# A change to a kernel

A Trainium2 kernel in Tile for eight cores. Each change is traced through the code before it is run; then its result is given, and at the end why.

## The inputs

From the reference program:

~~~python
D_MODEL = 2048
BATCH = 1
SEQ = 256
DEPTH = 2
CHUNK = 64
Q_BLOCK = 128
N_A = DEPTH // 2
N_B = DEPTH - N_A
PLE_DIM = 256
RMS_EPS = 1e-6
NEG_INF = -1e30
SB_HEAD_DIM = 128
SB_HEADS = D_MODEL // SB_HEAD_DIM
SB_WIDTH = SB_HEADS * SB_HEAD_DIM
QK_NOPE_DIM = 128
QK_ROPE_DIM = 64
V_HEAD_DIM = 128
MLA_HEADS = D_MODEL // V_HEAD_DIM
Q_LORA_RANK = D_MODEL // 4
KV_LORA_RANK = D_MODEL // 4
MLA_WIDTH = MLA_HEADS * V_HEAD_DIM
QK_HEAD_DIM = QK_NOPE_DIM + QK_ROPE_DIM
ROPE_THETA = 10000.0
DEPTH_2 = 1
MIX_WIDTH = D_MODEL
ATTN_WIDTH = MIX_WIDTH // 2
CONV_WIDTH = MIX_WIDTH - ATTN_WIDTH
N_HEADS = 8
HEAD_DIM = ATTN_WIDTH // N_HEADS
QK_DIM = HEAD_DIM // 2
CONV_K = 3
D_FF = ((8 * D_MODEL + 3 * 256 - 1) // (3 * 256)) * 256
N_BUCKETS = 32
MAX_DISTANCE = 128
NORM_EPS = 1e-6
SUBLN_EPS = 1e-5
IN_COLS = 3 * ATTN_WIDTH + 3 * CONV_WIDTH
_drawn_inputs = setup_float32
def setup_float32(seed=0):
    out = dict(first_inputs(seed))
    for name, value in second_inputs(seed + 1).items():
        if name != "x":
            out[name + "_2"] = value
    return out
def setup_float32(seed=0):
    import zlib
    import numpy as np
    out = dict(_drawn_inputs(seed))
    spreads = {}
    factors = {'lambda_q2_2': 8.0,
     'lambda_k2_2': 8.0,
     'subln_gain_2': 31.068,
     'conv_norm_gain_2': 22.538,
     'norm_ffn_post_2': 2.675,
     'lambda_q1_2': 64.0,
     'lambda_k1_2': 8.0}
    for name, (base, spread) in spreads.items():
        noise = np.random.default_rng([zlib.crc32(name.encode()), seed]).standard_normal(out[name].shape)
        drawn = base * np.exp(spread * noise) if base else spread * noise
        out[name] = __import__('jax').numpy.asarray(drawn.astype(out[name].dtype))
    for name, factor in factors.items():
        out[name] = (out[name] * factor).astype(out[name].dtype)
    return out
def setup_inputs():
    return {k: jnp.asarray(v).astype(jnp.bfloat16) for k, v in setup_float32(0).items()}
~~~

## The kernel

This version passes the check below. Parts that the changes do not touch are left out, as marked.

~~~python
import math
import ml_dtypes
import numpy as np
import concourse.bass as bass
from concourse import mybir
BF = mybir.dt.bfloat16
F32 = mybir.dt.float32
ALU = mybir.AluOpType
ACT = mybir.ActivationFunctionType
AX = mybir.AxisListType
ALL8 = ("core_a", "core_b", "hbm")
GROUPS = [list(range(8))]
NEG = -1e30
D = 2048
T = 256
EPS = 1e-6
def input_shard_spec():
    c3 = (None, None, ALL8)
    return {
        "norm_post": (None, ALL8),
        "w_out_a": c3,
        "w_uq": c3,
        "w_out_b": c3,
        "w_uk": (None, ALL8),
        "w_uv": (None, ALL8),
        "w_ple_proj": c3,
# ... lines 27 to 36 left out
def bucket(n):
    if n < 16:
        return n
    v = 16 + int(math.log(n / 16.0) / math.log(8.0) * 16 + 1e-9)
    return min(v, 31)
def const_tables():
# ... lines 43 to 57 left out
    cos, sin = np.cos(ang), np.sin(ang)
    cf = np.concatenate([np.concatenate([cos] * 4, axis=0), np.concatenate([-sin, sin, -sin, sin], axis=0)], axis=1)
    sel = np.zeros((8, 2 * 128))
    sel[0:4, 0:128] = 1.0 / 512
# ... lines 62 to 64 left out
    pt[4:8, :, 1] = 1.0
    return ident.astype(bf), cb, oh.astype(bf), cf.astype(np.float32), sel.astype(bf), pt
class InOrder:
    def __init__(self, tc, engine):
        self.tc, self.engine = tc, engine
    def __getattr__(self, name):
        call = getattr(self.engine, name)
        def ordered(*args, **how):
            return self.tc.keep_in_program_order(call(*args, **how))
        return ordered
class PoolOrder:
    def __init__(self, tc):
        self.tc, self.last = tc, None
    def run(self, call, ins=lambda r: r):
        if self.last is None:
            r = call()
        else:
            with self.tc.issue_after(self.last.ins):
                r = call()
        self.last = ins(r)
        return r
    def tensor_tensor(self, *args):
        return self.run(lambda: self.tc.nc.gpsimd.tensor_tensor(*args))
class Exchange:
    def __init__(self, tc, outs, sems, pool):
        self.pool = pool
        self.ctx = tc.collective(replica_groups=GROUPS, shared_outs=outs, sems=sems)
        self.cc = self.ctx.__enter__()
        self.n = 0
    def send(self, dst, src, **how):
        sem = self.cc.sems[self.n]
        self.n += 1
        inc = self.pool.run(lambda: self.cc.remote_dma_broadcast_einops(dst, src, remote_sem=sem, **how), lambda _: self.cc.last_trigger)
        self.cc.wait_inc(sem, inc, acquire=[dst])
    def close(self):
        self.ctx.__exit__(None, None, None)
def kernel(tc, ins, outs):
    from contextlib import ExitStack
    with ExitStack() as es:
        body(tc, tc.nc, ins, outs, es)
HALF = "R p f -> S p R f"
ROW = "R p f -> S (R p) f"
def body(tc, nc, ins, outs, es):
    G, SY = nc.gpsimd, nc.sync
    V, S, PE = [InOrder(tc, e) for e in (nc.vector, nc.scalar, nc.tensor)]
    PO = PoolOrder(tc)
    def load(out, in_, **how):
        tc.keep_in_program_order(SY.dma_start(out=out, in_=in_, **how))
    cst = es.enter_context(tc.sbuf_pool(name="cst", bufs=1))
# ... lines 114 to 119 left out
    def ps(shape=(128, 256), dt=F32):
        return psp.tile(list(shape), dt, tag="ps", name="ps")
    def t1k(dt=F32, tag="t1k", bufs=8):
        return tmp.tile([128, 256], dt, tag=tag, name=tag, bufs=bufs)
    def b1k(tag, bufs=3):
        return t1k(BF, tag, bufs)
# ... lines 126 to 128 left out
    oh_d = nc.inline_tensor(oh_np, name="oh_tab")
    cf_d = nc.inline_tensor(cf_np, name="cf_tab")
    sel_d = nc.inline_tensor(sel_np, name="sel_tab")
    pt_d = nc.inline_tensor(pt_np, name="pt_tab")
    def vec(ap):
        return ap.rearrange("(c p) -> c p", p=128)
    def wview(ap):
        return ap.rearrange("(c p) n -> p c n", p=128)
    xr = wp.tile([128, 2, D], BF, tag="w", name="xr")
    xv = ins["x"][0].rearrange("(b p) n -> p b n", p=128)
    def load_x(eng, i):
        return eng.dma_start(out=xr[:, :, i * 512:(i + 1) * 512], in_=xv[:, :, i * 512:(i + 1) * 512])
    idt = cst.tile([128, 128], BF, name="idt")
    gra = cst.tile([16, 128], BF, name="gra")
# ... lines 143 to 150 left out
    pid = SY.partition_id()
    pid4 = SY.snap(pid % 4)
    low = SY.snap(1 - pid // 4)
    high = SY.snap(pid // 4)
    def wtile(name):
        return wp.tile([128, 16, 256], BF, tag="w", name=name)
    def load_cols(name, view, n=8, t=None, lo=0, hi=None):
        t = wtile(name) if t is None else t
        step = 16 // n
        for i in range(lo, n if hi is None else hi):
            load(out=t[:, i * step:(i + 1) * step, :], in_=view[:, i * step:(i + 1) * step, :])
        return t
    wia = wview(ins["w_in_a"][0])
    def load_a(name, o):
        return load_cols(name, wia[:, :, bass.ds(pid * 256 + o * D, 256)], 4)
    wk, wq = load_a("wk", 1), load_a("wq", 0)
    cb = cst.tile([128, 6, 128], BF, name="cb")
    cbv = cb_d[:, :].rearrange("p (k n) -> p k n", n=128)
    load(out=cb[:, 0:2], in_=cbv[:, 0:2])
    neg_u, mask_a, mask_b, anti, dup64, same32b = [cb[:, i, :] for i in range(6)]
    wg, wv = load_a("wg", 3), load_a("wv", 2)
    off = {}
    nrow = 0
    wz = cst.tile([128, 256], BF, name="wz")
    V.memset(wz[:], 0.0)
    gr = cst.tile([128, 128], BF, name="gr")
    V.memset(gr[:], 0.0)
    def rows(name, ap, n, eng=G):
        nonlocal nrow
        eng.dma_start(out=gr[nrow:nrow + n, :], in_=ap)
        off[name] = nrow
        nrow += n
# ... lines 183 to 189 left out
    rows("ffnpre", vec(ins["norm_ffn_pre_2"][0]), 16)
    rows("ffnown", vec(ins["norm_ffn_pre_2"][0])[bass.ds(pid * 2, 2), :], 2, SY)
    rows("kvnown", vec(ins["kv_norm"][:])[bass.ds(pid * 2, 2), :], 2, SY)
    rows("convw", ins["conv_w_2"][0], 3)
    rows("convg", vec(ins["conv_norm_gain_2"][0]), 1)
    rows("subln", vec(ins["subln_gain_2"][0]), 1)
    rows("qln", vec(ins["q_latent_norm"][0])[bass.ds(pid4, 1), :], 1, SY)
    rows("kvln", vec(ins["kv_latent_norm"][:])[bass.ds(pid4, 1), :], 1, SY)
    ptt = cst.tile([128, 2], F32, name="ptt")
    load(out=ptt[:], in_=pt_d[bass.ds(pid, 1), :, :].rearrange("o p k -> (o p) k"))
    sel = cst.tile([8, 256], BF, name="sel")
    G.dma_start(out=sel[:], in_=sel_d[:, :])
    selq, selkv = sel[:, 0:128], sel[:, 128:256]
    lamr = act.tile([128, 4, 64], BF, name="lamr")
    for i, nm in enumerate(("lambda_q1_2", "lambda_k1_2", "lambda_q2_2", "lambda_k2_2")):
        G.dma_start(out=lamr[:, i, :], in_=ins[nm][0].partition_broadcast(128))
    oh = act.tile([32, 384], BF, name="oh")
    G.dma_start(out=oh[:], in_=oh_d[:, :])
    rb = act.tile([32, 1], BF, name="rb")
    G.dma_start(out=rb[:], in_=ins["rel_bias_2"][:, :])
    xo = act.tile([128, 2, 256], BF, name="xo")
    load(out=xo[:], in_=ins["x"][0].rearrange("(b p) n -> p b n", p=128)[:, :, bass.ds(pid * 256, 256)])
    pr = act.tile([128, 2, 2, 256], BF, name="pr")
    load(out=pr[:], in_=ins["p"][:, 0].rearrange("d (b p) n -> p d b n", p=128))
    wpp = act.tile([128, 2, 2, 256], BF, name="wpp")
    load(out=wpp[:], in_=ins["w_ple_proj"][:, :, :].rearrange("d (c p) n -> p d c n", p=128))
    woa = load_cols("woa", wview(ins["w_out_a"][0]))
    wpg0 = load_cols("wpg0", wview(ins["w_ple_gate"][0]), 8, None, 0, 4)
    LNQ_A, LNQ_B, LNQ_2 = -0.5 * math.log(128.0), -0.5 * math.log(192.0), -0.5 * math.log(64.0)
    cs = cst.tile([128, 8], F32, name="cs")
    for i, val in enumerate((EPS, 1e-5, LNQ_A, LNQ_B, LNQ_2)):
        V.memset(cs[:, i:i + 1], val)
    ones = cst.tile([128, 128], BF, name="ones")
    V.memset(ones[:], 1.0)
    neg_1 = cst.tile([128, 128], BF, name="neg_1")
    V.memset(neg_1[:], -1.0)
    ones128 = cst.tile([128, 128], BF, name="ones128")
    V.memset(ones128[:], 1.0 / 128)
    sel2048 = cst.tile([8, 128], BF, name="sel2048")
    V.memset(sel2048[:], 1.0 / 2048)
    sel1024 = cst.tile([8, 128], BF, name="sel1024")
    V.memset(sel1024[:], 1.0 / 1024)
    identf = cst.tile([128, 128], F32, name="identf")
    V.tensor_copy(identf[:], ident)
    def rsqrt(dst, src, scale=1.0, eps=0, ln_scale=None, power=-0.5):
        t = tmp.tile(list(src.shape), F32, tag="ln%d" % src.shape[-1], name="ln", bufs=3)
        S.activation(t[:], src, ACT.Ln, bias=cs[0:src.shape[0], eps:eps + 1], scale=scale)
        bias = 0.0 if ln_scale is None else cs[0:src.shape[0], ln_scale:ln_scale + 1]
        S.activation(dst, t[:], ACT.Exp, scale=power, bias=bias)
        return t
    def rsqrt0(dst, src):
        t = tmp.tile(list(src.shape), F32, tag="ln%d" % src.shape[-1], name="ln", bufs=3)
        S.activation(t[:], src, ACT.Ln)
        S.activation(dst, t[:], ACT.Exp, scale=-0.5)
        return t
    EXP_LN, EXP_TANH = "natural_log_exp_and_others", "exp_and_others"
    def sigmoid(dst, src):
        t = t1k(F32, "sgm", 3)
        n = src.shape[0]
        S.activation(t[0:n, :], src, ACT.Exp, scale=-1.0)
        S.activation(t[0:n, :], t[0:n, :], ACT.Ln, bias=1.0)
        S.activation(dst, t[0:n, :], ACT.Exp, scale=-1.0)
    scr = cst.tile([128, 16], BF, name="scr")
    ngate = 0
    def gate(ap):
        nonlocal ngate
        load(out=scr[0:1, ngate:ngate + 1], in_=ap)
        ngate += 1
    wrm = psw.tile([128, 512], F32, name="wrm")
    def warm(n):
        for _ in range(n):
            PE.matmul(wrm[:, 0:256], lhsT=wz[:, 0:128], rhs=wz[:], start=True, stop=True)
    xT = agp.tile([128, 16, 256], BF, tag="ag", name="xT")
    xg = agp.tile([128, 16, 256], BF, tag="ag", name="xg")
    ssq8 = act.tile([128, 2, 4], F32, name="ssq8")
    ssq = act.tile([128, 2], F32, name="ssq")
    junk = agp.tile([128, 2, 512], BF, tag="ag", name="junk")
    gpre0 = cst.tile([128, 16], F32, name="gpre0")
    warm(11)
    def transpose_x(q):
        pt = ps((128, 4, 256), BF)
        for c in range(4):
            for b in range(2):
                PE.transpose(pt[:, c, b * 128:(b + 1) * 128], xr[:, b, (4 * q + c) * 128:(4 * q + c + 1) * 128], ident)
        return pt
    def take_x(q, pt):
        if q == 1:
            for c in range(4):
                S.activation(xg[:, 4 * q + c, :], pt[:, c, :], ACT.Identity, scale=gpre0[:, 4 * q + c:4 * q + c + 1])
        else:
            V.tensor_tensor(xg[:, 4 * q:4 * q + 4, :], pt[:], gpre0[:, 4 * q:4 * q + 4].unsqueeze(2).to_broadcast([128, 4, 256]), ALU.mult)
        for b in range(2):
            S.activation(junk[:, b, :], xr[:, b, q * 512:(q + 1) * 512], ACT.Square, accum_out=ssq8[:, b, q:q + 1])
    def k_part(q):
        for h in range(2):
            for c in range(4 * q, 4 * q + 4):
                PE.matmul(pks[h][:], lhsT=wk[:, c, h * 128:(h + 1) * 128], rhs=xg[:, c, :], start=c == 0, stop=c == 15)
# ... lines 287 to 299 left out
    rt_a = act.tile([128, 2], F32, name="rt_a")
    V.tensor_reduce(ssq[:], ssq8[:], AX.X, ALU.add)
    lnt_a = rsqrt(rt_a[:], ssq[:], 1.0 / D)
    rt_ab = act.tile([128, 2], BF, name="rt_ab")
# ... lines 304 to 306 left out
    def mm(p, lhsTs, rhss, start=True, stop=True):
        n = len(lhsTs)
        for i in range(n):
            PE.matmul(p, lhsT=lhsTs[i], rhs=rhss[i], start=start and i == 0, stop=stop and i == n - 1)
    def cols(w, m, n=128):
        return [w[:, c, m * 128:m * 128 + n] for c in range(16)]
# ... lines 313 to 318 left out
    r_a = act.tile([128, 256], F32, name="r_a", tag="rx", bufs=2)
    V.tensor_copy(r_a[:], prb[:])
    rq_a = act.tile([128, 256], F32, name="rq_a", tag="rx", bufs=2)
    V.tensor_scalar(rq_a[:], prb[:], 128.0 ** -0.5, None, ALU.mult)
    mm(pqs[1][:], cols(wq, 1), xgs)
    kT = act.tile([128, 2, 256], BF, name="kT", tag="bk")
    qT = act.tile([128, 2, 256], BF, name="qT", tag="bq")
# ... lines 326 to 329 left out
    r_ah = act.tile([128, 256], F32, name="r_ah", tag="rr", bufs=4)
    V.tensor_scalar(r_ah[:], r_a[:], 0.5, None, ALU.mult)
    zs, wts = [], []
    def z_scores(h):
# ... lines 334 to 338 left out
        na = tmp.tile([128, 384], F32, tag="na", name="na")
# ... lines 340 to 342 left out
        sp = tmp.tile([128, 384], BF, tag="sp", name="sp")
        V.scalar_tensor_tensor(sp[:], z[:], 0.0, na[:], ALU.max, ALU.add)
        zs.append((z, sp))
    def weights(h):
        z, sp = zs[h]
        PE.matmul(z[:, 0:256], lhsT=neg_u, rhs=sp[:, 0:256], start=False, stop=False, skip_group_check=True)
        PE.matmul(z[:, 128:256], lhsT=neg_1[:], rhs=sp[:, 256:384], start=False, stop=True, skip_group_check=True)
        PE.matmul(z[:, 256:384], lhsT=neg_u, rhs=sp[:, 256:384], start=False, stop=True, skip_group_check=True)
        wT = tmp.tile([128, 384], BF, tag="wT", name="wT")
        S.activation(wT[:], z[:], ACT.Exp)
        wts.append(wT)
    vA = act.tile([128, 2, 256], BF, name="vA", tag="bv")
    def v_a(b):
        p = ps()
        mm(p[:], [xg[:, c, b * 128:(b + 1) * 128] for c in range(16)], [wv[:, c, :] for c in range(16)])
        S.activation(vA[:, b, :], p[:], ACT.Identity, scale=rt_a[:, b:b + 1])
    gss = [t1k(), t1k()]
    sgs = [t1k(), t1k()]
    def silu_tanh(m, p):
        V.tensor_tensor(gss[m][:], p[:], r_ah[:], ALU.mult)
        S.activation(sgs[m][:], gss[m][:], ACT.Tanh)
    def silu_mult(m):
        V.scalar_tensor_tensor(sgs[m][:], sgs[m][:], 1.0, gss[m][:], ALU.add, ALU.mult)
    z_scores(0)
    pgs_ = [ps()]
    mm(pgs_[0][:], cols(wg, 0)[0:5], xgs[0:5], stop=False)
    z_scores(1)
    mm(pgs_[0][:], cols(wg, 0)[5:16], xgs[5:16], start=False)
    weights(0)
    S.preload_act_table_set(EXP_TANH)
    silu_tanh(0, pgs_[0])
    v_a(0)
    weights(1)
    v_a(1)
    PE.matmul(wrm[:, 256:384], lhsT=gr[:], rhs=ident, start=True, stop=True)
    gn = cst.tile([128, 128], F32, name="gn")
    V.tensor_copy(gn[:], wrm[:, 256:384])
    silu_mult(0)
    def gain(name, n=1, i=0):
        return gn[:, off[name] + i:off[name] + i + n]
    def pv_out(p, v, w, h0, n=128):
        PE.matmul(p[:, 0:256], lhsT=v[:, 0, h0:h0 + n], rhs=w[:, 0:256], start=True, stop=False, skip_group_check=True)
        PE.matmul(p[:, 128:256], lhsT=v[:, 1, h0:h0 + n], rhs=w[:, 256:384], start=False, stop=True, skip_group_check=True)
    def ag_tile(name):
        return agp.tile([128, 2, 8, 256], BF, tag="ag", name=name)
    def st_tile(name):
        return act.tile([8, 256], BF, name=name, tag="st", bufs=2)
    pxo = ps((128, 2, 256), BF)
    for m in range(2):
        for b in range(2):
            PE.transpose(pxo[:, m, b * 128:(b + 1) * 128], xo[:, b, m * 128:(m + 1) * 128], ident)
    x_own = act.tile([128, 2, 256], F32, name="x_own", tag="res", bufs=2)
    S.copy(x_own[:], pxo[:])
    def ple_transpose(d, copy=True):
        pT = act.tile([128, 2, 256], BF, name=f"pT{d}", tag="pT")
        pp = ps((128, 2, 256), BF)
        for c in range(2):
            for b in range(2):
                PE.transpose(pp[:, c, b * 128:(b + 1) * 128], pr[:, d, b, c * 128:(c + 1) * 128], ident)
        if copy:
            S.copy(pT[:], pp[:])
        return pT, pp
    oAll = ag_tile("oAll")
    ex = Exchange(tc, [oAll[:]], 2, PO)
    oA = act.tile([128, 2, 256], BF, name="oA", tag="bo")
    pgs_.append(ps())
    mm(pgs_[1][:], cols(wg, 1)[0:5], xgs[0:5], stop=False)
    pos = [ps(), ps()]
    for h in range(2):
        pv_out(pos[h], vA, wts[h], h * 128)
    mm(pgs_[1][:], cols(wg, 1)[5:16], xgs[5:16], start=False)
    pT0, pp0 = ple_transpose(0, False)
    V.tensor_tensor(oA[:, 0, :], pos[0][:], sgs[0][:], ALU.mult)
    ex.send(oAll[:, 0], oA[:, 0], repeat=HALF)
    silu_tanh(1, pgs_[1])
    V.tensor_tensor(gss[1][:], pos[1][:], gss[1][:], ALU.mult)
    V.scalar_tensor_tensor(oA[:, 1, :], sgs[1][:], 1.0, gss[1][:], ALU.add, ALU.mult)
    ex.send(oAll[:, 1], oA[:, 1], repeat=HALF)
    ex.close()
    S.copy(pT0[:], pp0[:])
    gate(oA[0:1, 1, 0:1])
    cf = cst.tile([128, 512], F32, name="cf")
    load(out=cf[:], in_=cf_d[:, :])
    wkr = act.tile([128, 2, 128], BF, name="wkr", tag="k2")
    load(out=wkr[:, :, 0:64], in_=wview(ins["w_dkv"][:, :])[:, bass.ds(pid * 2, 2), 512:576])
    load_cols("wpg0", wview(ins["w_ple_gate"][0]), 8, wpg0, 4)
    wc = wp.tile([128, 16, 128], BF, tag="w", name="wc")
    wcv = (wview(ins["w_in_b"][0]), wview(ins["w_dkv"][:, :]))
    def load_wc(k):
        for i in range(4):
            load(out=wc[:, 4 * i:4 * i + 4], in_=wcv[k][:, 4 * i:4 * i + 4, bass.ds(pid4 * 128, 128)], cond=(low, high)[k])
    load(out=cb[:, 2:6], in_=cbv[:, 2:6])
    gb = cst.tile([128, 6, 16], BF, name="gb")
    gC = cst.tile([128, 1], F32, name="gC")
    gmix = cst.tile([128, 2], F32, name="gmix")
    gsub = cst.tile([128, 1], F32, name="gsub")
    nlam = act.tile([128, 1], F32, name="nlam")
    def gain_constants():
        tg = tmp.tile([128, 16], F32, tag="tg", name="tg")
        V.tensor_scalar(tg[:], gain("pre1", 16), ptt[:, 0:1], None, ALU.mult)
        V.scalar_tensor_tensor(gb[:, 0], gain("kvn", 16), ptt[:, 1:2], tg[:], ALU.mult, ALU.add)
        for i, nm in enumerate(("kvn", "pre1", "mixpre", "ffnpre")):
            V.tensor_copy(gb[:, 1 + i], gain(nm, 16))
        V.tensor_scalar(gC[:], gain("qln"), ptt[:, 0:1], None, ALU.mult)
        V.scalar_tensor_tensor(gC[:], gain("kvln"), ptt[:, 1:2], gC[:], ALU.mult, ALU.add)
        V.tensor_tensor(gmix[:], gain("mixpost", 2), gain("ffnown", 2), ALU.mult)
        V.tensor_scalar(gsub[:], gain("subln"), 0.8, None, ALU.mult)
    dcw = cst.tile([128, 3, 128], BF, name="dcw")
    def lambda_constant():
        for k in range(3):
            V.tensor_scalar(dcw[:, k], ident, gain("convw", 1, k), None, ALU.mult)
        lam = act.tile([128, 2], F32, name="lam")
        lp = tmp.tile([128, 2, 64], F32, tag="lp", name="lp", bufs=1)
        V.tensor_tensor(lp[:], lamr[:, 0:4:2, :], lamr[:, 1:4:2, :], ALU.mult)
        V.tensor_reduce(lam[:], lp[:], AX.X, ALU.add)
        S.activation(lam[:], lam[:], ACT.Exp)
        V.tensor_tensor(nlam[:], lam[:, 1:2], lam[:, 0:1], ALU.subtract)
        V.tensor_scalar(nlam[:], nlam[:], -0.2, None, ALU.add)
    def scale_w(w, i, n, eng=V):
        eng.tensor_tensor(w, w, gb[:, i].unsqueeze(2).to_broadcast([128, 16, n]), ALU.mult)
    def chunks(allt, j):
        return [allt[:, j, rr, :] for rr in range(8)]
    def wcols(w, j, m, n=128):
        return [w[:, 2 * rr + j, m * 128:m * 128 + n] for rr in range(8)]
    def ple_proj(d, pT):
        hp = act.tile([128, 2, 256], F32, name=f"hpp{d}", tag="hpp", bufs=2)
        for m in range(2):
            p = ps()
            mm(p[:], [wpp[:, d, c, m * 128:(m + 1) * 128] for c in range(2)], [pT[:, c, :] for c in range(2)])
            S.activation(hp[:, m], p[:], ACT.Copy, scale=0.5)
        return hp
    def pre_gate(y, wpg, rhss, m):
        p = []
        def part(lo, hi, copy=True):
            if lo == 0:
                p.append(ps())
            mm(p[0][:], cols(wpg, m)[lo:hi], rhss[lo:hi], start=lo == 0, stop=hi == 16)
            if hi == 16 and copy:
                S.copy(y[:, m], p[0][:])
            return p[0]
        return part
    S.preload_act_table_set(EXP_LN)
    ypre = act.tile([128, 2, 256], F32, name="ypre0", tag="ypre")
    pre_a = [pre_gate(ypre, wpg0, xTs, m) for m in range(2)]
    pre_a[0](0, 8)
    hpp = ple_proj(0, pT0)
    gain_constants()
    def row_mm(sqs):
        p = ps((1, 256))
        for i, sq in enumerate(sqs):
            PE.matmul(p[:], lhsT=ones[:, 0:1], rhs=sq, start=i == 0, stop=i == len(sqs) - 1)
        return p
    def row_stat(sqs, name):
        p = row_mm(sqs)
        row = act.tile([1, 256], BF, name=name, tag="row", bufs=2)
        S.copy(row[:], p[:])
        return row
    def sum_bc(st, sel_):
        p = ps()
        PE.matmul(p[:], lhsT=sel_, rhs=st[:], start=True, stop=True)
        return p
    def rbc_of(st, sel_, name, ln_scale=None):
        p = sum_bc(st, sel_)
        r = act.tile([128, 256], F32, name=name, tag="rr", bufs=4)
        t = rsqrt(r[:], p[:], ln_scale=ln_scale)
        return r, t
    def rtok_of(st, sel_, name):
        p = ps((128, 2))
        for b in range(2):
            PE.matmul(p[:, b:b + 1], lhsT=st[:, b * 128:(b + 1) * 128], rhs=sel_[:, 0:1], start=True, stop=True)
        r = act.tile([128, 2], F32, name=name)
        rsqrt(r[:], p[:])
        return r
    def out_proj(oall, wo, post, tagname, fill):
        goAll = ag_tile(tagname + "go")
        st = st_tile(tagname + "st1")
        ex = Exchange(tc, [goAll[:], st[:]], 3, PO)
        p = [ps(), ps()]
        for m in range(2):
            mm(p[m][:], wcols(wo, 0, m), chunks(oall, 0), stop=False)
        go = act.tile([128, 2, 256], BF, name="go", tag="go")
        sqs = []
        for m in range(2):
            mm(p[m][:], wcols(wo, 1, m), chunks(oall, 1), start=False)
            sq = b1k("sq")
            V.tensor_scalar(go[:, m, :], p[m][:], gain(post, 1, m), None, ALU.mult)
            if m == 0:
                ex.send(goAll[:, m], go[:, m], repeat=HALF)
            S.activation(sq[:], p[m][:], ACT.Square)
            sqs.append(sq[:])
        fill(0)
        row = row_stat(sqs, tagname + "row1")
        ex.send(st[:], row[:], repeat=ROW)
        ex.send(goAll[:, 1], go[:, 1], repeat=HALF)
        ex.close()
        fill(1)
        return go, goAll, st, sqs[1]
    def gate_stage(go, goAll, st, wpg, ys, hp, x_in, tagname, fill, late=None, part=None):
        xAll = ag_tile(tagname + "xAll")
        st2 = st_tile(tagname + "st2")
        ex = Exchange(tc, [xAll[:], st2[:]] + ([part[1][:]] if part else []), 4 if part else 3, PO)
        py = [ps(), ps()]
        mm(py[0][:], wcols(wpg, 0, 0), chunks(goAll, 0), stop=False)
# ... lines 546 to 553 left out
        r = act.tile([128, 256], F32, name=tagname + "r1", tag="rr", bufs=4)
        rsqrt(r[:], psum[:])
        S.preload_act_table_set(EXP_TANH)
        xb = act.tile([128, 2, 256], BF, name=tagname + "xb", tag="xb")
        xn = act.tile([128, 2, 256], F32, name=tagname + "xn", tag="res", bufs=2)
        sqs = []
        x1 = [t1k(F32, "x1", 2) for _ in range(2)]
        for m in range(2):
            PO.tensor_tensor(x1[m][:], go[:, m], r[:], ALU.mult)
            PO.tensor_tensor(x1[m][:], x1[m][:], x_in[:, m], ALU.add)
        t, sig = [t1k(), t1k()], [t1k(), t1k()]
        def gate_in(m, step):
            if step == 0:
                V.tensor_tensor(t[m][:], py[m][:], r[:], ALU.mult)
            else:
                V.tensor_tensor(t[m][:], t[m][:], ys[m], ALU.add)
                S.activation(sig[m][:], t[m][:], ACT.Tanh, scale=0.5)
        def gate_out(m, step):
            if step == 0:
                V.scalar_tensor_tensor(t[m][:], sig[m][:], 1.0, hp[:, m], ALU.add, ALU.mult)
            else:
                V.tensor_tensor(xb[:, m], t[m][:], x1[m][:], ALU.add)
                ex.send(xAll[:, m], xb[:, m], repeat=HALF)
        gate_in(0, 0)
        gate_in(0, 1)
        gate_out(0, 0)
        gate_out(0, 1)
        gate_in(1, 0)
        gate_in(1, 1)
        fill(0)
        gate_out(1, 0)
        gate_out(1, 1)
        for m in range(2):
            sq = b1k("sq")
            S.activation(sq[:], xb[:, m], ACT.Square)
            sqs.append(sq[:])
        if part:
            scale_wc(0, V)
            scale_wc(1, PO)
            pp_ = ps()
            mm(pp_[:], [part[0][:, m, :] for m in range(2)], [xb[:, m] for m in range(2)])
        row = row_stat(sqs, tagname + "row2")
        ex.send(st2[:], row[:], repeat=ROW)
        if part:
            pb_ = b1k("kab", 1)
            V.tensor_copy(pb_[:], pp_[:])
            ex.send(part[1][:], pb_[:], repeat=HALF)
        ex.close()
        for m in range(2):
            V.tensor_tensor(xn[:, m], t[m][:], x1[m][:], ALU.add)
        fill(1)
        fill(2)
        return xn, xAll, st2, sqs[1]
    bm = act.tile([128, 256], BF, name="bm")
    rv = act.tile([1, 384], BF, name="rv")
    V.memset(rv[:, 256:384], NEG)
    rv_d = nc.dram_tensor("rv_scratch", [1, 384], BF)
    def rel_bias():
        pb = ps((1, 384))
        PE.matmul(pb[:], lhsT=rb[:], rhs=oh[:], start=True, stop=True)
        S.copy(rv[:, 0:256], pb[:, 0:256])
    def rel_bias_store():
        S.dma_start(out=rv_d[:, :], in_=rv[:])
    def rel_bias_back():
        row = rv_d[:, :]
        S.dma_start(out=bm[:], in_=bass.AP(row.tensor, row.offset, [[1, 128], [1, 256]]))
    def fill_a(part):
        if part == 0:
            pre_a[0](8, 11)
        else:
            pre_a[0](11, 16)
            pre_a[1](0, 5)
    def scale_wc(j, eng):
        w = wc[:].rearrange("p (r j) n -> p j r n", j=2)[:, j]
        eng.tensor_tensor(w, w, gb[:, 0].rearrange("p (r j) -> p j r", j=2)[:, j].unsqueeze(2).to_broadcast([128, 8, 128]), ALU.mult)
    hps = [hpp, None]
    go, goAll, st, row = out_proj(oAll, woa, "post0", "a", fill_a)
    gate(row[0:1, 0:1])
    load_wc(0)
    vgb = wview(ins["w_in_b"][0])[:, :, bass.ds(512 + pid * 256, 256)]
    wgb = wtile("wgb")
    krAll = wp.tile([128, 8, 256], BF, tag="w", name="krAll")
    wuq = act.tile([128, 4, 2, 192], BF, name="wuq", tag="wuq")
    for i in range(4):
        load(out=wuq[:, i], in_=ins["w_uq"][0][i * 128:(i + 1) * 128, :].rearrange("p (h n) -> p h n", h=2))
    load_cols("wgb", vgb, 4, wgb, 0, 2)
    load_wc(1)
    cos_t, sin_t = cf[:, 0:256], cf[:, 256:512]
    wqr = act.tile([128, 4, 2, 128], BF, name="wqr")
    wuk = act.tile([128, 4, 256], BF, name="wuk", tag="wuk")
    wuv = act.tile([128, 4, 256], BF, name="wuv", tag="wuv")
    wob = wtile("wob")
    wpg1 = wtile("wpg1")
    win2 = wview(ins["w_in_2"][0])
    w2 = [wtile(f"w2_{k}") for k in range(3)]
    def load2(blocks, lo=0, hi=4):
        for b in blocks:
            for i in range(lo, hi):
                load(out=w2[b // 2][:, 4 * i:4 * i + 4, (b % 2) * 128:(b % 2) * 128 + 128], in_=win2[:, 4 * i:4 * i + 4, bass.ds(pid * 128 + b * 1024, 128)])
    def scale2(b, eng=V, lo=0, n=16):
        w = w2[b // 2][:, lo:lo + n, (b % 2) * 128:(b % 2) * 128 + 128]
        eng.tensor_tensor(w, w, gb[:, 3, lo:lo + n].unsqueeze(2).to_broadcast([128, n, 128]), ALU.mult)
    ys_a = [ypre[:, 0], None]
    def late_a(part):
        if part == 0:
            pre_a[1](5, 10)
        else:
            ys_a[1] = pre_a[1](10, 16, False)[:]
            rope_weights()
    def rope_weights():
        V.tensor_tensor(wkr[:, :, 0:64], wkr[:, :, 0:64], gain("kvnown", 2).unsqueeze(2).to_broadcast([128, 2, 64]), ALU.mult)
        for i in range(2):
            V.tensor_copy(wkr[:, :, 64 + i * 32:96 + i * 32], wkr[:, :, (i ^ 1) * 32:(i ^ 1) * 32 + 32])
    def fill_ga(part):
        if part == 0:
            hps.extend(ple_transpose(1, False))
            warm(14)
        elif part == 1:
            S.copy(hps[2][:], hps[3][:])
    x2, x2All, st2, row2 = gate_stage(go, goAll, st, wpg0, ys_a, hpp, x_own, "a", fill_ga, late_a, (wkr, krAll))
    hpp1 = hps[1]
    gate(row2[0:1, 0:1])
    load(out=wuk[:], in_=wview(ins["w_uk"][:, :]))
    def load_late():
        load(out=wuv[:], in_=wview(ins["w_uv"][:, :]))
        load_cols("wgb", vgb, 4, wgb, 2)
    def load_w(t, src, n=8):
        step = 16 // n
        for i in range(n):
            load(out=t[:, i * step:(i + 1) * step, :], in_=wview(src)[:, i * step:(i + 1) * step, :])
    cAll = agp.tile([128, 8, 256], BF, tag="ag", name="cAll")
    st3 = st_tile("st3")
    ex = Exchange(tc, [cAll[:], st3[:]], 2, PO)
    pc = ps()
    mm(pc[:], [wc[:, 2 * rr, :] for rr in range(8)], chunks(x2All, 0), stop=False)
    hpp1 = ple_proj(1, hps[2])
    rel_bias()
    mm(pc[:], [wc[:, 2 * rr + 1, :] for rr in range(8)], chunks(x2All, 1), start=False)
    x2s = [x2All[:, c % 2, c // 2, :] for c in range(16)]
    ub = act.tile([128, 256], BF, name="ub")
    S.activation(ub[:], pc[:], ACT.Identity, scale=gC[:])
    ex.send(cAll[:], ub[:], repeat=HALF)
    usq = b1k("sq")
    S.activation(usq[:], pc[:], ACT.Square)
    S.preload_act_table_set(EXP_LN)
    def scale_gate(eng, lo, col):
        w = wgb[:, lo:lo + 8, col:col + 128]
        eng.tensor_tensor(w, w, gb[:, 2, lo:lo + 8].unsqueeze(2).to_broadcast([128, 8, 128]), ALU.mult)
    scale_gate(V, 0, 0)
    pg0 = ps()
    mm(pg0[:], cols(wgb, 0)[0:6], x2s[0:6], stop=False)
    psq = row_mm([usq[:]])
    psum2 = sum_bc(st2, sel2048[:])
    ms = act.tile([1, 256], F32, name="ms")
    V.tensor_scalar(ms[:], psum2[0:1, :], 128.0 * EPS, 128.0 * EPS * EPS, ALU.mult, ALU.add)
    pkr = ps()
    mm(pkr[:], [ident] * 8, [krAll[:, rr] for rr in range(8)])
    mm(pg0[:], cols(wgb, 0)[6:8], x2s[6:8], start=False, stop=False)
    row3 = act.tile([1, 256], BF, name="row3", tag="row", bufs=2)
    V.tensor_tensor(row3[:], psq[:], ms[:], ALU.add)
    ex.send(st3[:], row3[:], repeat=ROW)
    r2 = act.tile([128, 256], F32, name="r2", tag="rr", bufs=4)
    rsqrt(r2[:], psum2[:])
    ex.close()
    rel_bias_store()
    for h in range(2):
        V.tensor_copy(wqr[:, :, 0, h * 64:h * 64 + 64], wuq[:, :, h, 128:192])
        for i in range(2):
            V.tensor_copy(wqr[:, :, 1, h * 64 + i * 32:h * 64 + i * 32 + 32], wuq[:, :, h, 128 + (i ^ 1) * 32:160 + (i ^ 1) * 32])
    gate(usq[0:1, 0:1])
    load_late()
    load2((0,))
    load_w(wob, ins["w_out_b"][0])
    load_w(wpg1, ins["w_ple_gate"][1])
    for lo, col in ((0, 128), (8, 0), (8, 128)):
        scale_gate(PO, lo, col)
    csk = act.tile([128, 256], F32, name="csk")
    V.tensor_tensor(csk[0:64, :], cos_t[0:64, :], r2[0:64, :], ALU.mult)
    V.tensor_tensor(csk[64:128, :], sin_t[64:128, :], r2[64:128, :], ALU.mult)
    sgB = act.tile([128, 2, 256], F32, name="sgB")
    gB = [t1k(), t1k()]
    kab = b1k("kab", 1)
    V.tensor_tensor(kab[:], pkr[:], csk[:], ALU.mult)
    pqr = [ps(), ps()]
    for k in range(2):
        mm(pqr[k][:], [wqr[:, c, k, :] for c in range(4)], [cAll[:, c, :] for c in range(4)])
    prkv = sum_bc(st3, selkv)
    prt = ps((128, 4))
    for i, b in enumerate((1, 0)):
        PE.matmul(prt[:, i:i + 1], lhsT=st3[:, b * 128:(b + 1) * 128], rhs=selq[:, 0:1], start=True, stop=True)
    for b in range(2):
        PE.matmul(prt[:, 2 + b:3 + b], lhsT=st3[:, b * 128:(b + 1) * 128], rhs=selkv[:, 0:1], start=True, stop=True)
    qa, qb = t1k(), t1k()
    V.tensor_tensor(qa[:], pqr[0][:], cos_t, ALU.mult)
    V.tensor_tensor(qb[:], pqr[1][:], sin_t, ALU.mult)
    qr = act.tile([128, 256], BF, name="qr", tag="q2")
    V.tensor_tensor(qr[:], qa[:], qb[:], ALU.add)
    rkv = act.tile([128, 256], F32, name="rkv", tag="rr", bufs=4)
    rsqrt0(rkv[:], prkv[:])
    rtk = act.tile([128, 4], F32, name="rtk")
    lnt = rsqrt0(rtk[:], prt[:])
    rq_t = act.tile([128, 2], F32, name="rq_t")
    S.activation(rq_t[:], lnt[:, 0:2], ACT.Exp, scale=-0.5, bias=cs[:, 3:4])
    r2h = act.tile([128, 256], F32, name="r2h", tag="rx", bufs=2)
    V.tensor_scalar(r2h[:], r2[:], 0.5, None, ALU.mult)
    pk = [ps(), ps()]
    kn = act.tile([128, 2, 256], BF, name="kn", tag="bk")
    for h in range(2):
        mm(pk[h][:], [wuk[:, c, h * 128:(h + 1) * 128] for c in range(4)], [cAll[:, 4 + c, :] for c in range(4)])
        V.tensor_tensor(kn[:, h], pk[h][:], rkv[:], ALU.mult)
    pkd = ps()
    PE.matmul(pkd[:], lhsT=dup64, rhs=kab[:], start=True, stop=True)
    kr = act.tile([128, 256], BF, name="kr")
    S.copy(kr[:], pkd[:])
    pq = [ps(), ps()]
    qn = act.tile([128, 2, 256], BF, name="qn", tag="bq")
    for h in range(2):
        mm(pq[h][:], [wuq[:, c, h, 0:128] for c in range(4)], [cAll[:, c, :] for c in range(4)])
        S.copy(qn[:, h], pq[h][:])
    def softmax_rows(s, scale=None):
        mx = tmp.tile([128, 2], F32, tag="mx", name="mx", bufs=4)
        V.reduce_max(mx[:, 0:1], s[:, 0:256], AX.X, negate=True)
        V.reduce_max(mx[:, 1:2], s[:, 256:384], AX.X, negate=True)
        if scale is not None:
            V.tensor_tensor(mx[:], mx[:], scale, ALU.mult)
        e = tmp.tile([128, 384], F32, tag="na", name="e")
        sm = tmp.tile([128, 2], F32, tag="sm", name="sm", bufs=4)
        for i, (lo, hi) in enumerate(((0, 256), (256, 384))):
            S.activation(e[:, lo:hi], s[:, lo:hi], ACT.Exp, bias=mx[:, i:i + 1], scale=1.0 if scale is None else scale[:, i:i + 1], accum_out=sm[:, i:i + 1])
        return e, sm
    def transpose_w(w):
        p = ps((128, 384), BF)
        PE.transpose(p[:, 0:128], w[:, 256:384], ident)
        PE.transpose(p[:, 128:256], w[:, 0:128], ident)
        PE.transpose(p[:, 256:384], w[:, 128:256], ident)
        wT = tmp.tile([128, 384], BF, tag="wT", name="wT")
        V.tensor_copy(wT[:], p[:])
        return wT
    S.preload_act_table_set(EXP_TANH)
    scs = []
    for h in range(2):
        s = ps((128, 384))
        scs.append(s)
        hs = slice(h * 64, h * 64 + 64)
        PE.matmul(s[:, 0:256], lhsT=qn[:, h, 128:256], rhs=kn[:, h, :], start=True, stop=False, skip_group_check=True)
        PE.matmul(s[:, 0:256], lhsT=qr[hs, 128:256], rhs=kr[hs, :], start=False, stop=False, skip_group_check=True)
        PE.matmul(s[:, 128:256], lhsT=ident, rhs=mask_b, start=False, stop=True, skip_group_check=True)
        PE.matmul(s[:, 256:384], lhsT=qn[:, h, 0:128], rhs=kn[:, h, 0:128], start=True, stop=False, skip_group_check=True)
        PE.matmul(s[:, 256:384], lhsT=qr[hs, 0:128], rhs=kr[hs, 0:128], start=False, stop=False, skip_group_check=True)
        PE.matmul(s[:, 256:384], lhsT=ident, rhs=mask_b, start=False, stop=True, skip_group_check=True)
    ess = [softmax_rows(s, rq_t[:]) for s in scs]
    oBall = ag_tile("oBall")
    ex = Exchange(tc, [oBall[:]], 2, PO)
    oB = act.tile([128, 2, 256], BF, name="oB", tag="bo")
    vB = act.tile([128, 2, 256], BF, name="vB", tag="bv")
    pbs, wTs = [None] * 2, [None] * 2
    def probs(h):
        e, sm = ess[h]
        pbs[h] = tmp.tile([128, 384], BF, tag="pb", name="pb")
        V.reciprocal(sm[:], sm[:])
        V.tensor_scalar(pbs[h][:, 0:256], e[:, 0:256], sm[:, 0:1], None, ALU.mult)
        V.tensor_scalar(pbs[h][:, 256:384], e[:, 256:384], sm[:, 1:2], None, ALU.mult)
    def silu_b(m, p):
        V.tensor_tensor(gB[m][:], p[:], r2h[:], ALU.mult)
        S.activation(sgB[:, m], gB[m][:], ACT.Tanh)
    def silu_b_end(m):
        V.scalar_tensor_tensor(sgB[:, m], sgB[:, m], 1.0, gB[m][:], ALU.add, ALU.mult)
    probs(0)
    mm(pg0[:], cols(wgb, 0)[8:16], x2s[8:16], start=False)
    silu_b(0, pg0)
    pg1 = ps()
    mm(pg1[:], cols(wgb, 1)[0:8], x2s[0:8], stop=False)
    for b in range(2):
        p = ps()
        mm(p[:], [cAll[:, 4 + c, b * 128:(b + 1) * 128] for c in range(4)], [wuv[:, c, :] for c in range(4)])
        S.activation(vB[:, b, :], p[:], ACT.Identity, scale=rtk[:, 2 + b:3 + b])
    probs(1)
    for h in range(2):
        wTs[h] = transpose_w(pbs[h])
    silu_b_end(0)
    mm(pg1[:], cols(wgb, 1)[8:11], x2s[8:11], start=False, stop=False)
    pos = [ps(), ps()]
    for h in range(2):
        pv_out(pos[h], vB, wTs[h], h * 128)
    mm(pg1[:], cols(wgb, 1)[11:16], x2s[11:16], start=False)
    V.tensor_tensor(oB[:, 0, :], pos[0][:], sgB[:, 0], ALU.mult)
    ex.send(oBall[:, 0], oB[:, 0], repeat=HALF)
    silu_b(1, pg1)
    V.tensor_tensor(gB[1][:], pos[1][:], gB[1][:], ALU.mult)
    V.scalar_tensor_tensor(oB[:, 1, :], sgB[:, 1], 1.0, gB[1][:], ALU.add, ALU.mult)
    ex.send(oBall[:, 1], oB[:, 1], repeat=HALF)
    ex.close()
    ypre1 = act.tile([128, 2, 256], F32, name="ypre1", tag="ypre")
    S.preload_act_table_set(EXP_LN)
    rel_bias_back()
    scale2(0, PO)
    lambda_constant()
    gate(oB[0:1, 1, 0:1])
    load2((1,), 0, 3)
    pre_b = [pre_gate(ypre1, wpg1, x2s, m) for m in range(2)]
    pre_b[0](0, 16)
    def fill_b(part):
        if part == 0:
            pre_b[1](0, 3)
        elif part == 1:
            scale2(1, V, 0, 12)
            pre_b[1](3, 16)
    go, goAll, st, row = out_proj(oBall, wob, "post1", "b", fill_b)
    gate(row[0:1, 0:1])
    load2((1,), 3)
    load2((4,))
    def fill_gb(part):
        if part == 0:
            warm(22)
        elif part == 2:
            S.preload_act_table_set(EXP_LN)
            scale2(1, V, 12, 4)
            scale2(4)
            warm(2)
    x4, x4All, st4, row4 = gate_stage(go, goAll, st, wpg1, [ypre1[:, m] for m in range(2)], hpp1, x2, "b", fill_gb)
    gate(row4[0:1, 0:1])
    load2((2, 5, 3))
    wo2 = load_cols("wo2", wview(ins["w_out_2"][0]))
    wgf, wuf = [None] * 3, [None] * 3
    vgf, vuf = wview(ins["w_gate_2"][0]), wview(ins["w_up_2"][0])
    def ffn_w(dst, nm, g, v, n=256, lo=0, hi=8):
        if dst[g] is None:
            dst[g] = wtile(f"{nm}{g}")
        for i in range(lo, hi):
            load(out=dst[g][:, 2 * i:2 * i + 2, 0:n], in_=v[:, 2 * i:2 * i + 2, g * 256:g * 256 + n])
    ffn_w(wgf, "wgf", 0, vgf, 256, 0, 6)
    def early_parts(w, name):
        y = act.tile([128, 256], F32, name=name)
        xs = [x4fAll[:, c % 2, c // 2, :] for c in range(16)]
        p = []
        def first():
            p.append(ps())
            mm(p[0][:], cols(w, 0)[0:8], xs[0:8], stop=False)
        def second():
            mm(p[0][:], cols(w, 0)[8:16], xs[8:16], start=False)
            S.copy(y[:], p[0][:])
            return y
        return first, second
    def xj(w, k):
        return [[w[:, 2 * rr + j, k * 128:(k + 1) * 128] for rr in range(8)] for j in range(2)]
    def proj2(k):
        p = ps()
        for j in range(2):
            mm(p[:], xj(w2[k // 2], k % 2)[j], chunks(x4All, j), start=j == 0, stop=j == 1)
        return p
    pq2, pk2 = ps(), ps()
    for p_, k in ((pq2, 0), (pk2, 1)):
        mm(p_[:], xj(w2[0], k)[0], chunks(x4All, 0), stop=False)
    psum4 = sum_bc(st4, sel2048[:])
    r4 = act.tile([128, 256], F32, name="r4", tag="rr", bufs=4)
    ln4 = rsqrt(r4[:], psum4[:])
    r4s = act.tile([128, 256], F32, name="r4s", tag="rx", bufs=2)
    S.activation(r4s[:], ln4[:], ACT.Exp, scale=-0.5, bias=cs[:, 4:5])
    r4q = act.tile([128, 256], F32, name="r4q")
    S.activation(r4q[:], ln4[:], ACT.Exp, scale=-1.0)
    r4_t = rtok_of(st4, sel2048[:], "r4_t")
    x4fAll = ag_tile("x4fAll")
    for j in range(2):
        gj = gb[:, 4].rearrange("p (r j) -> p j r", j=2)[:, j].unsqueeze(2).to_broadcast([128, 8, 256])
        PO.tensor_tensor(x4fAll[:, j], x4All[:, j], gj, ALU.mult)
    scale2(5, PO)
    scale2(3, PO, 8, 8)
    for p_, k in ((pk2, 1), (pq2, 0)):
        mm(p_[:], xj(w2[0], k)[1], chunks(x4All, 1), start=False)
    k2 = act.tile([128, 256], BF, name="k2", tag="k2")
    V.tensor_tensor(k2[:], pk2[:], r4[:], ALU.mult)
    q2 = act.tile([128, 256], BF, name="q2", tag="q2")
    V.tensor_tensor(q2[:], pq2[:], r4s[:], ALU.mult)
    scale2(2, V, 0, 8)
    pv2 = ps((128, 2, 128))
    v2 = act.tile([128, 2, 128], BF, name="v2")
    def v_2(b):
        mm(pv2[:, b, :], [x4All[:, c % 2, c // 2, b * 128:(b + 1) * 128] for c in range(16)], [w2[1][:, c, 0:128] for c in range(16)])
    x4s = [x4All[:, c % 2, c // 2, :] for c in range(16)]
    pgc, phc, pgb = ps(), ps(), ps()
    def proj(p, b, lo, hi):
        mm(p[:], [w2[b // 2][:, c, (b % 2) * 128:(b % 2) * 128 + 128] for c in range(lo, hi)], x4s[lo:hi], start=lo == 0, stop=hi == 16)
# ... lines 936 to 945 left out
    es_ = [softmax_rows(s) for s in scs]
    scale2(2, V, 8, 8)
    proj(pgc, 4, 4, 16)
    for b in range(2):
# ... lines 950 to 956 left out
    wd = tmp.tile([128, 384], BF, tag="pb", name="wd")
# ... lines 958 to 962 left out
    V.tensor_tensor(tgc[:], pgc[:], r4q[:], ALU.mult)
    scale2(3, V, 0, 8)
    proj(phc, 5, 0, 5)
    po = ps()
# ... lines 967 to 975 left out
    hh = act.tile([128, 258], BF, name="hh")
# ... lines 977 to 982 left out
    st5 = st_tile("st5")
    ex = Exchange(tc, [acAll[:], st5[:]], 3, PO)
    ac = act.tile([128, 2, 256], BF, name="ac", tag="bo")
    ra = t1k()
# ... lines 987 to 997 left out
    fT = act.tile([128, 6, 256], BF, name="fT", tag="wuq")
# ... lines 999 to 1008 left out
    st6 = st_tile("st6")
    ex = Exchange(tc, [mAll[:], st6[:]], 3, PO)
    pa = [ps(), ps()]
    for m in range(2):
# ... lines 1013 to 1019 left out
    rc = act.tile([128, 256], F32, name="rc", tag="rr", bufs=4)
    rsqrt(rc[:], psum5[:])
    mb = act.tile([128, 2, 256], BF, name="mb", tag="mb")
    mix = act.tile([128, 2, 256], F32, name="mix")
# ... lines 1024 to 1043 left out
    def wide(nm):
        return [wp.tile([128, 8, 512], BF, tag="w", name=f"{nm}{k}") for k in range(2)]
    def load_wide(t, v, k):
        for i in range(4):
            load(out=t[k][:, 2 * i:2 * i + 2, 0:448], in_=v[:, 8 * k + 2 * i:8 * k + 2 * i + 2, 256:704])
    wgw, wuw = wide("wgw"), wide("wuw")
    for t_, v_, k in ((wgw, vgf, 0), (wgw, vgf, 1), (wuw, vuf, 0)):
        load_wide(t_, v_, k)
    pmg, pmu = ps(), ps()
    def m_part(p_, w_, j, lo, hi):
        mm(p_[:], [w_[:, 2 * rr + j, 0:128] for rr in range(lo, hi)], chunks(mAll, j)[lo:hi], start=j == 0 and lo == 0, stop=j == 1 and hi == 8)
# ... lines 1055 to 1060 left out
    r6b = act.tile([128, 256], BF, name="r6b")
    ln6 = rsqrt(r6b[:], psum6[:])
    r6 = act.tile([128, 256], F32, name="r6", tag="rr", bufs=4)
    S.activation(r6[:], ln6[:], ACT.Exp, scale=-0.5)
    x5g = ag_tile("x5g")
    for lo, n, eng in ((0, 1, V), (6, 2, PO), (1, 1, V), (2, 1, V), (3, 1, V), (4, 2, V)):
        r6q = r6b[:].unsqueeze(1).to_broadcast([128, n, 256])
        for j in range(2):
# ... lines 1069 to 1072 left out
    x5t = act.tile([128, 8, 2, 32], F32, name="x5t", tag="wuv")
    ex = Exchange(tc, [st7[:], x5t[:]], 2, PO)
    x5 = act.tile([128, 2, 256], F32, name="x5", tag="res", bufs=2)
    sqs = []
# ... lines 1077 to 1082 left out
    def xk(c):
        return x5g[:, c % 2, c // 2, :]
    def unit(w, lo, c0=0, c1=16, p=None):
        p = ps() if p is None else p
        for c in range(c0, c1):
            PE.matmul(p[:], lhsT=w[c // 8][:, c % 8, lo:lo + 128], rhs=xk(c), start=c == 0, stop=c == 15)
        return p
    def gate_of(p):
        h = t1k()
        V.tensor_tensor(h[:], p[:], r5[:], ALU.mult)
        th = t1k()
        sigmoid(th[:], h[:])
        V.tensor_tensor(h[:], h[:], r5[:], ALU.mult)
        return h, th
    def glu(k, g, up):
        h, th = g
        V.tensor_tensor(h[:], h[:], th[:], ALU.mult)
        V.tensor_tensor(fT[:, k, :], up[:], h[:], ALU.mult)
# ... lines 1101 to 1117 left out
    for k in range(3):
        t = wp.tile([128, 2, D], BF, tag="w", name=f"wd{k}")
        for j in range(2):
            kk = 2 * k + j
            n = 128 if kk < 5 else 64
            for i in range(2):
                load(out=t[0:n, j, i * 1024:(i + 1) * 1024], in_=wdn[kk * 128:kk * 128 + n, i * 1024:(i + 1) * 1024])
        wd_.append(t)
    load(out=wd_[2][64:128, 1, :], in_=wdn[0:64, :])
    gfb = act.tile([128, 512], BF, name="gfb")
    for i in range(4):
        load(out=gfb[i * 32:(i + 1) * 32, :], in_=ins["norm_ffn_post_2"][0][i * 512:(i + 1) * 512].partition_broadcast(32))
    for k in range(2):
        PO.run(lambda: G.tensor_copy(wgw[k][:, :, 448:512], wuw[k][:, :, 384:448]))
    pg2 = unit(wgw, 0)
    pg3 = unit(wgw, 128, 0, 4)
    psum7 = sum_bc(st7, sel2048[:])
    unit(wgw, 128, 4, 16, pg3)
    r5 = act.tile([128, 256], F32, name="r5", tag="rr", bufs=4)
# ... lines 1137 to 1144 left out
    x5p = act.tile([128, 2, 2, 4, 32], F32, name="x5p", tag="wuk")
# ... lines 1146 to 1162 left out
    x5T = act.tile([128, 512], F32, name="x5T", tag="hpp", bufs=2)
# ... lines 1164 to 1167 left out
    same32 = cst.tile([128, 128], F32, name="same32")
# ... lines 1169 to 1171 left out
    snd = agp.tile([128, 4, 8, 4, 32], BF, tag="ag", name="snd")
    rcv = agp.tile([128, 4, 8, 4, 32], BF, tag="ag", name="rcv")
    ex = Exchange(tc, [rcv[:]], 4, PO)
    fgT = act.tile([128, 512], F32, name="fgT")
    part = act.tile([128, 4], F32, name="part")
    fsq = b1k("sq")
    def total(q):
        p = ps((128, 128))
        for rr in range(8):
            PE.matmul(p[:], lhsT=rcv[:, q, rr].rearrange("p m t -> p (m t)"), rhs=ident, start=rr == 0, stop=rr == 7)
        S.activation(fsq[:, 0:128], p[:], ACT.Square, accum_out=part[:, q:q + 1])
        V.tensor_tensor(fgT[:, q * 128:(q + 1) * 128], p[:], gfb[:, q * 128:(q + 1) * 128], ALU.mult)
# ... lines 1184 to 1207 left out
    fs = act.tile([128, 1], F32, name="fs")
    rsqrt(fs[:], pfs[:])
    oT = act.tile([128, 2, 256], BF, name="oT")
    fin = ag_tile("fin")
    ex = Exchange(tc, [fin[:]], 2, PO)
    for hf in range(2):
        hs = slice(hf * 256, hf * 256 + 256)
# ... lines 1215 to 1222 left out
~~~

## The check

Each version is built for the chip and then run in the instruction-level simulator with its race detector on. The run must end, and the outputs must be finite and agree with the reference within bounds. A version can fail by a data race, a semaphore race, a deadlock, NaN or inf, wrong values, a read of memory that it has not written, or a refusal by the build. The simulator fills memory that was never written with NaN and refuses most reads of bytes that still belong to an earlier tile. Tile gives a tile its slot at its first write; tiles of one tag take their slots in the order in which the code first writes them, while other ready work may be reordered; a deadlock over slots is found when the kernel is built.

## Change 1, to the kernel above

~~~diff
--- before.py
+++ after.py
@@ -422,15 +422,14 @@
     S.copy(pT0[:], pp0[:])
     gate(oA[0:1, 1, 0:1])
     cf = cst.tile([128, 512], F32, name="cf")
-    load(out=cf[:], in_=cf_d[:, :])
     wkr = act.tile([128, 2, 128], BF, name="wkr", tag="k2")
     load(out=wkr[:, :, 0:64], in_=wview(ins["w_dkv"][:, :])[:, bass.ds(pid * 2, 2), 512:576])
     load_cols("wpg0", wview(ins["w_ple_gate"][0]), 8, wpg0, 4)
     wc = wp.tile([128, 16, 128], BF, tag="w", name="wc")
     wcv = (wview(ins["w_in_b"][0]), wview(ins["w_dkv"][:, :]))
     def load_wc(k):
-        for i in range(4):
-            load(out=wc[:, 4 * i:4 * i + 4], in_=wcv[k][:, 4 * i:4 * i + 4, bass.ds(pid4 * 128, 128)], cond=(low, high)[k])
+        for i in range(2):
+            load(out=wc[:, 8 * i:8 * i + 8], in_=wcv[k][:, 8 * i:8 * i + 8, bass.ds(pid4 * 128, 128)], cond=(low, high)[k])
     load(out=cb[:, 2:6], in_=cbv[:, 2:6])
     gb = cst.tile([128, 6, 16], BF, name="gb")
     gC = cst.tile([128, 1], F32, name="gC")
@@ -629,14 +628,13 @@
     hps = [hpp, None]
     go, goAll, st, row = out_proj(oAll, woa, "post0", "a", fill_a)
     gate(row[0:1, 0:1])
-    load_wc(0)
     vgb = wview(ins["w_in_b"][0])[:, :, bass.ds(512 + pid * 256, 256)]
     wgb = wtile("wgb")
     krAll = wp.tile([128, 8, 256], BF, tag="w", name="krAll")
     wuq = act.tile([128, 4, 2, 192], BF, name="wuq", tag="wuq")
     for i in range(4):
         load(out=wuq[:, i], in_=ins["w_uq"][0][i * 128:(i + 1) * 128, :].rearrange("p (h n) -> p h n", h=2))
-    load_cols("wgb", vgb, 4, wgb, 0, 2)
+    load_wc(0)
     load_wc(1)
     cos_t, sin_t = cf[:, 0:256], cf[:, 256:512]
     wqr = act.tile([128, 4, 2, 128], BF, name="wqr")
@@ -673,8 +671,10 @@
     x2, x2All, st2, row2 = gate_stage(go, goAll, st, wpg0, ys_a, hpp, x_own, "a", fill_ga, late_a, (wkr, krAll))
     hpp1 = hps[1]
     gate(row2[0:1, 0:1])
-    load(out=wuk[:], in_=wview(ins["w_uk"][:, :]))
+    load_cols("wgb", vgb, 4, wgb, 0, 2)
     def load_late():
+        load(out=cf[:], in_=cf_d[:, :])
+        load(out=wuk[:], in_=wview(ins["w_uk"][:, :]))
         load(out=wuv[:], in_=wview(ins["w_uv"][:, :]))
         load_cols("wgb", vgb, 4, wgb, 2)
     def load_w(t, src, n=8):
@@ -722,7 +722,7 @@
             V.tensor_copy(wqr[:, :, 1, h * 64 + i * 32:h * 64 + i * 32 + 32], wuq[:, :, h, 128 + (i ^ 1) * 32:160 + (i ^ 1) * 32])
     gate(usq[0:1, 0:1])
     load_late()
-    load2((0,))
+    load2((0,), 0, 2)
     load_w(wob, ins["w_out_b"][0])
     load_w(wpg1, ins["w_ple_gate"][1])
     for lo, col in ((0, 128), (8, 0), (8, 128)):
@@ -849,25 +849,26 @@
     scale2(0, PO)
     lambda_constant()
     gate(oB[0:1, 1, 0:1])
-    load2((1,), 0, 3)
+    load2((0,), 2)
+    load2((1,), 0, 1)
     pre_b = [pre_gate(ypre1, wpg1, x2s, m) for m in range(2)]
     pre_b[0](0, 16)
     def fill_b(part):
         if part == 0:
             pre_b[1](0, 3)
         elif part == 1:
-            scale2(1, V, 0, 12)
+            scale2(1, V, 0, 4)
             pre_b[1](3, 16)
     go, goAll, st, row = out_proj(oBall, wob, "post1", "b", fill_b)
     gate(row[0:1, 0:1])
-    load2((1,), 3)
+    load2((1,), 1)
     load2((4,))
     def fill_gb(part):
         if part == 0:
             warm(22)
         elif part == 2:
             S.preload_act_table_set(EXP_LN)
-            scale2(1, V, 12, 4)
+            scale2(1, V, 4, 12)
             scale2(4)
             warm(2)
     x4, x4All, st4, row4 = gate_stage(go, goAll, st, wpg1, [ypre1[:, m] for m in range(2)], hpp1, x2, "b", fill_gb)
~~~

### Trace

1. The diff, hunk by hunk:
- Hunk 1 removes the load of `cf` (cst pool, f32 [128, 512]) from the place after the first exchange. It also changes `load_wc` from four DMAs of 4 chunks to two of 8 chunks of `wc` (pool tag "w").
- Hunk 2 moves `load_wc(0)` behind the `wuq` loads and removes `load_cols("wgb", vgb, 4, wgb, 0, 2)` from there.
- Hunk 3 puts that `wgb` load after `gate(row2[0:1, 0:1])`, and moves the `cf` and `wuk` loads into `load_late`.
- Hunk 4 makes `load2((0,))` into `load2((0,), 0, 2)` (tile `w2[0]`, tag "w").
- Hunk 5 adds `load2((0,), 2)` after `gate(oB...)`. For block 1 it loads a quarter, then the other three quarters, and the scales become `scale2(1, V, 0, 4)` and `scale2(1, V, 4, 12)`.
No semaphore, PSUM tile or matmul is changed.

2. `load_wc`: the new slices are `wc[:, 8 * i:8 * i + 8]` for i = 0 and 1, so 0:8 and 8:16. Source chunks carry the same indices, column range `bass.ds(pid4 * 128, 128)` and `cond`. Shapes are [128, 8, 128] on both sides, and all 16 chunks are covered. The DMA has 128 × 8 runs of 256 bytes plus completions. The Trainium skill's DMA page limits a queue engine to 65,535 descriptors, and 128 partitions spread over 16 engines, so each gets about 64 runs. Legal and complete.

3. Who reads `wc` first? `scale_wc(0, V)` and `scale_wc(1, PO)` inside `gate_stage`, after `load_wc(0)` and `load_wc(1)` in the code. Both loads still precede the call to `gate_stage(..., (wkr, krAll))`. Low and high conditions are complementary (`1 - pid // 4` and `pid // 4`), so one of the two fills the tile on every core. Closed.

4. `cf`: its slices are named by `cos_t, sin_t = cf[:, 0:256], cf[:, 256:512]`, which is only a view. The first printed reads are `V.tensor_tensor(csk[0:64, :], cos_t[0:64, :], ...)` and the `sin_t` partner, below `load_late()`. `load_late` now begins with `load(out=cf[:], in_=cf_d[:, :])`. The writer comes first in the code, so Tile records a dependency from it to the reads. The unseen lines of `gate_stage` come before `cos_t` exists, though `cf` itself does exist there; what they hold cannot be told, and nothing printed suggests a use of `cf`.

5. `wuk`: [128, 4, 256], loaded inside `load_late`; its first read is `wuk[:, c, h * 128:(h + 1) * 128]` in the `pk` matmuls, after `load_late()`. The other tile of tag "wuk", `x5p`, is written much later. Order within the tag is unchanged.

6. `wgb`: `load_cols` with n = 4 gives step 4, so lo 0, hi 2 fills chunks 0:4 and 4:8. The first reader is `scale_gate(V, 0, 0)`, chunks 0:8, columns 0:128, after the moved load. `mm(pg0[:], cols(wgb, 0)[0:6], ...)` and `[6:8]` stay inside those chunks. `load_late` fills 8:16 before the three `scale_gate(PO, ...)` calls, which cover (0:8, 128:256) and both halves of 8:16. Every byte is written before its read.

7. Could the later first write of `wgb` disturb slots of tag "w"? Formerly `wgb` was first written before `krAll`, whose first write lies in `gate_stage`; now `krAll` comes first. The number of buffers in `wp` stands in left-out lines. The earlier tiles `xr`, `wk`, `wq`, `wg` and `wv` have their printed readers in the first attention, before the first exchange's output is consumed. Neither tile therefore has to wait on a reader that comes after it in the code among the printed lines. `krAll` is read by `pkr` and `wgb` by `pg0` and `pg1`, after both are written. No cycle appears; with the buffer count unseen, this is a weak close.

8. Block 1 of `w2`: `load2((1,), 0, 1)` with b = 1 writes `w2[0]`, chunks 0:4, columns 128:256. `scale2(1, V, 0, 4)` takes lo = 0, n = 4, chunks 0:4, in `fill_b(1)`. Then `load2((1,), 1)` runs i = 1, 2, 3, chunks 4:16, and `scale2(1, V, 4, 12)` takes 4:16 in `fill_gb(2)`. The gain slice `gb[:, 3, 4:16]` has 12 columns, broadcast to [128, 12, 128]. Loads, scales and ranges agree, and each chunk is scaled once.

9. Block 0 of `w2`: is it whole when scaled? `load2((0,), 0, 2)` runs i = 0 and 1 and writes `w2[0][:, 0:4, 0:128]` and `w2[0][:, 4:8, 0:128]`. The next touch in the code is after the second attention:
`rel_bias_back()`
`scale2(0, PO)`
`lambda_constant()`
`gate(oB[0:1, 1, 0:1])`
`load2((0,), 2)`
`scale2(0, PO)` has the defaults lo = 0, n = 16, so `w = w2[0][:, 0:16, 0:128]` is read and written in place by `tensor_tensor`. Chunks 8:16 are loaded only by the call three lines below.

10. Does anything else write chunks 8:16 of columns 0:128 earlier? `w2[0]` holds blocks 0 and 1 only. Block 1 uses columns 128:256 and is loaded later still. No memset of the tile is printed. Dependencies are taken from the order of the code, so the multiply cannot wait for a DMA traced after it; instead the DMA becomes a later write that waits for the multiply. The in-place multiply thus reads 8 × 128 bf16 elements per partition that belong to `w2_0` but were never written under that name. The slot either holds bytes of an earlier "w" tile or memory never filled.

11. Would the run survive that read, there is a second consequence: the DMA then lays raw weights over chunks 8:16, with no later `scale2(0, ...)` in the printed code. The `pq2` and `pk2` matmuls on `w2[0]` would use unscaled values there, which is a wrong-value fault. It comes after the read.

12. Ranking. The read in `scale2(0, PO)` is certain on every schedule, since program order puts the load of the last two quarters behind it. The missing scale follows later. The moves of `cf`, `wuk`, `wgb` and `wc`, and the split of block 1, are consistent in the printed lines. The forecast is a refusal of that read of chunks 8:16 of `w2[0]` as unwritten or stale memory.

Verdict before the run: it reads memory that it has not written, or goes out of bounds (chance of passing: 3 in 100).

### Result

The version read memory that it had not written, or went out of bounds.

~~~text
concourse.bass_interp.WorkerFailure: Worker process crashed during simulation: 2 (exit code 1), 6 (exit code 1)
Worker 2 raised RuntimeError: Attempt to read data for sbuf tensor w2_0_671 (id: 92) accessed memory that's potentially conflicting with
- xr_115 (line 137, id: 6)
(The other workers' errors are in this exception's `raised`, and on stderr.)
~~~

## Trying a fix

Steps 9 to 11 found this: the refused read of `w2_0_671` is `scale2(0, PO)` over chunks 8:16, whose bytes still belong to `xr_115` (line 137). That call must stop at chunk 8; chunks 8:16 need one scale behind `load2((0,), 2)`, as `fill_b` does for block 1.

~~~diff
--- before.py
+++ after.py
@@ -847,5 +847,5 @@
     S.preload_act_table_set(EXP_LN)
     rel_bias_back()
-    scale2(0, PO)
+    scale2(0, PO, 0, 8)
     lambda_constant()
     gate(oB[0:1, 1, 0:1])
@@ -858,4 +858,5 @@
             pre_b[1](0, 3)
         elif part == 1:
+            scale2(0, V, 8, 8)
             scale2(1, V, 0, 4)
             pre_b[1](3, 16)
~~~

Pool scales chunks 0:8, loaded before; Vector scales 8:16 in `fill_b(1)`, after their load and before `pq2`. Each of the 16 chunks is scaled once, with 8 gain columns per call. The Vector wait adds no cycle: the next call, `scale2(1, V, 0, 4)`, already waits for a load issued later. What remains is a fault hidden in left-out lines, such as an earlier reader of `cf`; that weighs little. Chance of passing: 90 in 100.

The patched version passed the check.

The patched version passed in the simulator and was not run on a chip. The run confirms the split at chunk 8 as a cure: each half of block 0 is scaled once, after its load. All moves of the change stay. Given up is Pool's scaling of chunks 8:16, which now adds to the Vector engine's work in `fill_b(1)`. Mending on Pool, with those chunks scaled below `load2((0,), 2)`, looks possible but was not tested.

## Why change 1 failed

Tile takes dependencies from the traced order, so an in-place multiply waits only for loads that stand above it in the code. `scale2(0, PO)` kept its defaults `lo=0, n=16` when the load above it shrank to half the chunks. Before the change `load2((0,))` filled all 16 chunks first.

A chip would be harmed (not run): by the code, the late DMA lays raw weights over chunks 8 to 15, no printed line scales them again, and the `pq2` matmuls, which take columns 0:128 of `w2[0]`, use them.

The trace in hindsight. The forecast before the run was right. Step 9 decided it; step 10 rightly ruled out another writer and left open whether the slot held an earlier tile's bytes, which the message settles. Step 11's second fault, the missing gain on chunks 8 to 15, is absent from the patched version, where `scale2(0, V, 8, 8)` follows their load. Step 11 is false in one point: `pk2` takes `xj(w2[0], 1)`, columns 128:256 of block 1, so only `pq2` would have used the unscaled values. Step 4's remark that the unseen lines of `gate_stage` come before `cos_t` exists holds only for where the function is written; both calls stand below `cos_t, sin_t = ...`. Step 7 rested on the unseen buffer count of `wp`, and step 4 on left-out lines of `gate_stage`; the patched version keeps those moves and passed, which supports both.

To carry over. When a load is split and part of it moved later, check each read of that tile, in-place operations with default ranges included, against the chunks loaded by the lines above it.
